# A change to a kernel

A Trainium2 kernel in Tile. Each change is traced through the code before it is run; then its result is given, and at the end why.

## The inputs

From the reference program:

~~~python
D_MODEL = 1024
BATCH = 1
SEQ = 256
DEPTH = 2
GRID_W = 64
CTX_LEN = 256
EPS = 1e-6
F32 = jnp.float32
A_HEADS = 8
A_KV_HEADS = 2
A_GROUP = A_HEADS // A_KV_HEADS
A_HEAD_DIM = 64
A_WINDOW = 128
A_BLOCK = 128
A_SCALE = A_HEAD_DIM ** -0.5
A_Q_W = A_HEADS * A_HEAD_DIM
A_KV_W = A_KV_HEADS * A_HEAD_DIM
ROPE_THETA = 10000.0
ROPE_AXIS_DIM = A_HEAD_DIM // 2
B_HEADS = 4
B_HEAD_DIM = 128
B_W = B_HEADS * B_HEAD_DIM
B_CONV = 5
B_CHUNK = 64
C_HEADS = 4
C_HEAD_DIM = 128
C_W = C_HEADS * C_HEAD_DIM
C_CHUNK = 64
N_BRANCH = 3
BRANCH_WIDTHS = (A_Q_W, B_W, C_W)
MIX_W = A_Q_W + B_W + C_W
D_FF = 2816
N_MOD = 9
IN_WIDTHS = (A_Q_W, A_KV_W, A_KV_W,
             3 * B_W, B_W, 2 * B_HEADS, 2 * B_HEADS,
             C_W, 2 * C_W, C_W, C_W,
             N_BRANCH * D_MODEL)
IN_W = sum(IN_WIDTHS)
kernel_name = "hybrid_gqa_deltanet_hgrn2_dit_block"
_drawn_inputs = setup_inputs
def setup_inputs(seed: int = 0) -> dict:
    key = jax.random.key(seed)
    ks = jax.random.split(key, 20)
    D = D_MODEL
    nrm = lambda k, shape, s: jax.random.normal(k, shape, F32) * s
    dt = jnp.exp(jax.random.uniform(ks[16], (DEPTH, 2, B_HEADS), F32, math.log(1e-3), math.log(1e-1)))
    return {
        "x": nrm(ks[0], (BATCH, SEQ, D), 1.0),
        "c": nrm(ks[1], (BATCH, D), 1.0),
        "ctx": nrm(ks[2], (BATCH, CTX_LEN, D), 1.0),
        "c_ctx": nrm(ks[3], (D,), 1.0),
        "w_ada": nrm(ks[4], (DEPTH, D, N_MOD * D), 0.5 * D ** -0.5),
        "b_ada": nrm(ks[5], (DEPTH, N_MOD * D), 0.02),
        "norm_g": 1.0 + nrm(ks[6], (DEPTH, 3, D), 0.02),
        "w_ffn_gu": nrm(ks[7], (DEPTH, 2, D, 2 * D_FF), D ** -0.5),
        "w_ffn_d": nrm(ks[8], (DEPTH, 2, D_FF, D), D_FF ** -0.5),
        "w_in": nrm(ks[9], (DEPTH, D, IN_W), D ** -0.5),
        "w_branch": nrm(ks[10], (DEPTH, MIX_W, D), A_Q_W ** -0.5),
        "w_out": nrm(ks[11], (DEPTH, D, D), D ** -0.5),
        "a_qk_norm": 1.0 + nrm(ks[12], (DEPTH, 2, A_HEAD_DIM), 0.02),
        "a_sink": nrm(ks[13], (DEPTH, A_HEADS), 0.5),
        "b_conv": nrm(ks[14], (DEPTH, B_CONV, 3 * B_W), B_CONV ** -0.5),
        "b_a_log": jnp.log(jax.random.uniform(ks[15], (DEPTH, 2, B_HEADS), F32, 1.0, 16.0)),
        "b_dt_bias": dt + jnp.log(-jnp.expm1(-dt)),
        "b_norm": 1.0 + nrm(ks[17], (DEPTH, B_HEAD_DIM), 0.02),
        "c_lb": nrm(ks[18], (DEPTH, 2, C_W), 0.1),
        "c_norm": 1.0 + nrm(ks[19], (DEPTH, C_HEAD_DIM), 0.02),
    }
def setup_inputs(seed=0):
    import zlib
    import numpy as np
    out = dict(_drawn_inputs(seed))
    spreads = {}
    factors = {'norm_g': 6.221,
     'a_qk_norm': 8.0,
     'a_sink': 8.0,
     'b_a_log': 4.001,
     'b_norm': 8.0,
     'c_lb': 8.0,
     'c_norm': 8.0}
    for name, (base, spread) in spreads.items():
        noise = np.random.default_rng([zlib.crc32(name.encode()), seed]).standard_normal(out[name].shape)
        drawn = base * np.exp(spread * noise) if base else spread * noise
        out[name] = jnp.asarray(drawn.astype(out[name].dtype))
    for name, factor in factors.items():
        out[name] = (out[name] * factor).astype(out[name].dtype)
    return out
~~~

## The kernel

This version passes the check below. Parts that the changes do not touch are left out, as marked.

~~~python
from collections import deque
from contextlib import ExitStack
import concourse.bass as bass
import concourse.tile as tile
from concourse import mybir
from concourse._compat import with_exitstack
F32 = mybir.dt.float32
F32R = mybir.dt.float32r
BF16 = mybir.dt.bfloat16
AF = mybir.ActivationFunctionType
ALU = mybir.AluOpType
AX = mybir.AxisListType
PSUM = bass.MemoryType.PSUM
P = 128
D = 1024
KT = D // P
S = 256
T = 2 * S
DFF = 2816
NG = DFF // P
NMOD = 9
EPS = 1e-6
HB = 4
US_B0, US_C0, US_A0 = 1.5, 0.5, 1.5
US_B1, US_C1, US_A1 = 1.5, 0.5, 1.5
PS = (4, 4)
US_F = 4.0
NEG = -1e30
O_AQ, O_AK, O_AV = 0, 512, 640
O_B, O_Z, O_BA = 768, 2304, 2816
O_CQ, O_CF, O_CI, O_CO, O_G = 2832, 3344, 4368, 4880, 5392
C_ID, C_GT, C_LE, C_LT, C_GE, C_LV, C_ROPE = 0, 128, 256, 384, 512, 640, 640 + 384
C_NF = C_ROPE + 2 * 64
C_NB = C_NF + 128
C_END = C_NB + 128
# ... lines 36 to 50 left out
        same = (j // (2 * s)) == (i // (2 * s))
# ... lines 52 to 63 left out
def kernel_body(ctx: ExitStack, tc: tile.TileContext, x, c, ctx_in, c_ctx, w_ada, b_ada, norm_g,
# ... lines 65 to 68 left out
    const = ctx.enter_context(tc.tile_pool(name="const", bufs=1))
    hpool = ctx.enter_context(tc.tile_pool(name="hpool", bufs=1))
    wpool = ctx.enter_context(tc.tile_pool(name="wpool", bufs=3))
    spool = ctx.enter_context(tc.tile_pool(name="spool", bufs=2))
    dram = ctx.enter_context(tc.tile_pool(name="dram", bufs=1, space=bass.MemoryType.DRAM))
    pm = ctx.enter_context(tc.tile_pool(name="pm", bufs=PS[0], space=PSUM))
    psmall = ctx.enter_context(tc.tile_pool(name="ps", bufs=PS[1], space=PSUM))
    phase = {}
    uid = [0]
    def nm(s):
        uid[0] += 1
        return f"{s}_{uid[0]}"
    def open_x():
        phase["x"] = ctx.enter_context(ExitStack())
        phase["xp"] = phase["x"].enter_context(tc.tile_pool(name=nm("xp"), bufs=1))
    def xtile(tag, shape=(P, T), bufs=1):
        return phase["xp"].tile(list(shape), F32, tag=tag, name=nm(tag), bufs=bufs)
    def pmm():
        return pm.tile([P, 512], F32, tag="mm", name=nm("mm"))
    def psm():
        return psmall.tile([P, 512], F32, tag="sm", name=nm("sm"))
    def dump(name, ap):
        if name in dbg:
            nc.sync.dma_start(out=dbg[name], in_=ap)
    last_of = {}
    def inorder(key, ins):
        if key in last_of:
            tc.add_manual_dep(ins.ins, last_of[key].name,
                              mybir.DependencyInfo(mybir.DependencyClass.NoSync, mybir.DependencyReason.DATA),
                              reason="slots in program order")
        last_of[key] = ins.ins
        return ins
    mm = nc.tensor.matmul
    act = nc.scalar.activation
    tt = nc.vector.tensor_tensor
    ts = nc.vector.tensor_scalar
    stt = nc.vector.scalar_tensor_tensor
    def bc(ap, axis, shape):
        return ap.unsqueeze(axis).to_broadcast(shape)
    cs = const.tile([P, C_NF], F32, name="cs")
    nc.sync.dma_start(out=cs, in_=cst[:, :C_NF])
    xrow = []
    for src in (ctx_in, x):
        rows = []
        for t in range(2):
            r = wpool.tile([P, D], F32, tag=f"w{'rl'[t]}", name=nm("xr"), padded_shape=[P, 4 * 272])
# ... lines 115 to 117 left out
    ident = cs[:, C_ID:C_ID + P]
# ... lines 119 to 121 left out
    ones = const.tile([P, P], F32, name="ones")
    nc.vector.memset(ones, 1.0)
    identb = const.tile([P, P], BF16, name="identb")
    nc.vector.tensor_copy(out=identb, in_=ident)
    negm = const.tile([P, 2, P], BF16, name="negm")
    cn = spool.tile([P, 2, P], F32, tag="adas", name=nm("cn"), bufs=1)
    nc.sync.dma_start(out=cn, in_=cst[:, C_NF:].rearrange("p (d i) -> p d i", d=2))
    nc.vector.tensor_copy(out=negm, in_=cn)
    lvmi = const.tile([P, 2, 6, 32], mybir.dt.int32, name="lvmi")
    nc.vector.tensor_copy(out=lvmi, in_=lvm)
    def transpose_to(ps, src, k=P):
        nc.tensor.transpose(ps, src, ident[:k, :k])
    vrow = const.tile([84, P], F32, name="vrow")
# ... lines 135 to 140 left out
    vec = const.tile([P, 84], F32, name="vec")
    ps = psm()
    transpose_to(ps[:, :84], vrow, 84)
    nc.vector.tensor_copy(out=vec, in_=ps[:, :84])
    bada, convw = [], []
    for L in range(2):
        r = spool.tile([72, P], F32, tag="vr", name=nm("vr"))
        nc.sync.dma_start(out=r, in_=b_ada[L].rearrange("(k p) -> k p", p=P))
        ps = psm()
        transpose_to(ps[:, :72], r, 72)
        t = const.tile([P, 72], F32, name=nm("bada"))
        nc.vector.tensor_copy(out=t, in_=ps[:, :72])
        bada.append(t)
        r = spool.tile([60, P], F32, tag="vr", name=nm("vr"))
        nc.sync.dma_start(out=r, in_=b_conv[L].rearrange("t (k p) -> (t k) p", p=P))
        ps = psm()
        transpose_to(ps[:, :60], r, 60)
        t = const.tile([P, 60], F32, name=nm("convw"))
        nc.vector.tensor_copy(out=t, in_=ps[:, :60])
        convw.append(t)
    normg = vec[:, 16:64].rearrange("p (l j k) -> p l j k", l=2, j=3)
    csil = const.tile([P, KT, 2], F32, name="csil")
    act(csil[:, :, 0], vec[:, 8:16], AF.Silu)
    act(csil[:, :, 1], vec[:, 0:8], AF.Silu)
    csp = const.tile([P, KT, 32], F32, name="csp")
# ... lines 166 to 168 left out
    lbm = const.tile([P, 4, 8], F32, name="lbm")
# ... lines 170 to 174 left out
    nc.vector.reciprocal(out=lbm[:, 3], in_=lbm[:, 3])
    lb = const.tile([P, 2, 8], F32, name="lb")
# ... lines 177 to 179 left out
    for L in range(2):
        t = const.tile([P, 152], F32, name=nm("small"))
# ... lines 182 to 188 left out
    xt = [xtile(f"x{k}") for k in range(KT)]
    for s_, src in ((0, ctx_in), (1, x)):
# ... lines 191 to 202 left out
    def wload(src, kn, tag="wr"):
        n = src.shape[1]
        r = wpool.tile([P, kn, n], F32, tag=tag, name=nm(tag), bufs=2 if tag == "wa" else 3,
                       padded_shape=[P, 4, 256 if tag == "wa" else 272])
        inorder(tag, nc.sync.dma_start(out=r, in_=src.rearrange("(k p) n -> p k n", p=P)))
        return r
    def wsplit(src, kn):
        return wparts(wload(src, kn), kn, src.shape[1])
    def wparts(r, kn, n):
        hi = wpool.tile([P, kn, n], F32R, tag="wh", name=nm("wh"), padded_shape=[P, 4, 272])
        inorder("wh", nc.scalar.copy(out=hi, in_=r))
        lo = wpool.tile([P, kn, n], F32R, tag="wl", name=nm("wl"), padded_shape=[P, 4, 272])
        inorder("wl", tt(lo, r, hi.bitcast(F32), ALU.subtract))
        return hi, lo
    def wload_parts(src):
        kt = src.shape[0] // P
        for k0 in range(0, kt, 4):
            kn = min(4, kt - k0)
            hi, lo = wsplit(src[k0 * P:(k0 + kn) * P, :], kn)
            yield [(hi[:, k], lo[:, k]) for k in range(kn)]
    def wblock(src):
        return sum(wload_parts(src), [])
    def mm3(ps, w, a, first, last):
        i = mm(ps, w[0], a[0], start=first, stop=False)
        if first:
            inorder("mm", i)
        mm(ps, w[0], a[1], start=False, stop=False)
        mm(ps, w[1], a[0], start=False, stop=last)
    mods = [const.tile([P, 72, 2], F32, name=f"mod{L}") for L in range(2)]
    modA = [const.tile([P, 3, KT, 2], F32, name=f"modA{L}") for L in range(2)]
    modG = [const.tile([P, 3, KT, 2], F32, name=f"modG{L}") for L in range(2)]
    def ada(L, m0, m1, tags=("wa",)):
        n_w = 0
        for m in range(m0, m1):
            for q in range(2):
                ps = psm()
                for hh in range(2):
                    n0 = m * D + q * 512 + hh * 256
                    w = []
                    for k0 in (0, 4):
                        w.append(wload(w_ada[L, k0 * P:(k0 + 4) * P, n0:n0 + 256], 4, tags[n_w % len(tags)]))
                        n_w += 1
                    for k in range(KT):
                        g = k % 4
                        mm(ps[32 * g:32 * g + 32, hh * 256:(hh + 1) * 256], csp[:, k], w[k // 4][:, g],
                           start=(k < 4), stop=(k >= 4))
                    if hh == 0:
                        yield 1.1
                sb = spool.tile([P, 512], F32, tag="adas", name=nm("adas"), bufs=1)
                nc.scalar.copy(out=sb, in_=ps)
                pt = psm()
                for k in range(4):
                    transpose_to(pt[:, k * P:(k + 1) * P], sb[:, k * P:(k + 1) * P])
                av = spool.tile([P, 4, 2], F32, tag="adav", name=nm("adav"))
                nc.vector.tensor_reduce(out=av, in_=pt.rearrange("p (k g s) -> p k s g", k=4, g=4)[:, :, 0:2],
                                        axis=AX.X, op=ALU.add)
                c_ = m * KT + 4 * q
                tt(mods[L][:, c_:c_ + 4], av, bc(bada[L][:, c_:c_ + 4], 2, [P, 4, 2]), ALU.add)
                if q == 0:
                    yield 1.7
            mv = mods[L][:, m * KT:(m + 1) * KT]
            j, kind = divmod(m, 3)
            if kind == 1:
                stt(modA[L][:, j], mv, 1.0, bc(normg[:, L, j], 2, [P, KT, 2]), ALU.add, ALU.mult)
            if kind == 2:
                ts(modG[L][:, j], mv, 0.5 if j != 1 else 1.0, None, ALU.mult)
            yield 1.7
    fillers = deque()
    credit = [0.0]
    class Work:
        def __init__(self, gen):
            self.gen, self.done, self.holds = gen, False, False
        def step(self):
            try:
                cost = next(self.gen)
                self.holds = cost < 0
                return abs(cost)
            except StopIteration:
                self.done, self.holds = True, False
                return 0.0
        def finish(self):
            while not self.done:
                self.step()
    def fill(us):
        credit[0] = min(credit[0] + us, 8.0)
        while fillers and credit[0] > 0:
            credit[0] -= fillers[0].step()
            if fillers[0].done:
                fillers.popleft()
    def settle():
        for w in list(fillers):
            while w.holds:
                w.step()
    def need(works):
        settle()
        for w in works:
            w.finish()
            if w in fillers:
                fillers.remove(w)
    def drive(makers, us):
        active, i = [], 0
        while active or i < len(makers):
            if i < len(makers) and (not active or (len(active) < 2 and active[-1][1])):
                active.append([makers[i](), False])
                i += 1
            for a in list(active):
                try:
                    if next(a[0]) == "mid":
                        a[1] = True
                except StopIteration:
                    active.remove(a)
            fill(us)
    ssq = [None]
    def square(k, c0):
        sq = xtile("sq", bufs=2)
        act(sq[:, c0:], xt[k][:, c0:], AF.Square)
        if k == 0:
            ssq[0] = xtile("ssq")
            nc.vector.tensor_copy(out=ssq[0][:, c0:], in_=sq[:, c0:])
        else:
            tt(ssq[0][:, c0:], ssq[0][:, c0:], sq[:, c0:], ALU.add)
    def norm(L, j, c0):
        nt = (T - c0) // P
        ps = psm()
        for t in range(nt):
            mm(ps[:, t:t + 1], ssq[0][:, c0 + t * P:c0 + (t + 1) * P], ones[:, :1], start=True, stop=True)
        v = spool.tile([P, 4], F32, tag="nv", name=nm("nv"))
        ts(v[:, :nt], ps[:, :nt], 1.0 / D, EPS, ALU.mult, ALU.add)
        nc.vector.reciprocal(out=v[:, :nt], in_=v[:, :nt])
        act(v[:, :nt], v[:, :nt], AF.Sqrt)
        dg = xtile("dg", (P, 4, P))
        tt(dg[:, :nt], bc(ident, 1, [P, nt, P]), bc(v[:, :nt], 2, [P, nt, P]), ALU.mult)
        rs = psm()
        mm(rs[:, :nt * P], ones, dg[:, :nt].rearrange("p t i -> p (t i)"), start=True, stop=True)
        h = []
        for k in range(KT):
            u = xtile("hu", bufs=2)
            tt(u[:, c0:], xt[k][:, c0:], rs[:, :nt * P], ALU.mult)
            for s_ in range(c0 // S, 2):
                sl = slice(s_ * S, (s_ + 1) * S)
                ts(u[:, sl], u[:, sl], modA[L][:, j, k, s_:s_ + 1], mods[L][:, 3 * j * KT + k, s_:s_ + 1],
                   ALU.mult, ALU.add)
            hk = hpool.tile([P, 2, T], F32R, tag=f"h{k}", name=nm("h"))
            nc.scalar.copy(out=hk[:, 0, c0:], in_=u[:, c0:])
            tt(hk[:, 1, c0:], u[:, c0:], hk[:, 0, c0:].bitcast(F32), ALU.subtract)
            h.append(hk)
        return h
    def xadd(k, ps, G, c0):
        for s_ in range(c0 // S, 2):
            sl = slice(s_ * S, (s_ + 1) * S)
            stt(xt[k][:, sl], ps[:, sl], G[:, k, s_:s_ + 1], xt[k][:, sl], ALU.mult, ALU.add)
    def ffn(L, j, f, c0, sqs, us=0.0, between=None):
        def blocks(n0):
            return [wload_parts(w_ffn_gu[L, f, :, o:o + 256]) for o in (n0, DFF + n0)]
        first = blocks(0)
        early = [next(first[0]), next(first[1]), next(first[0])]
        h = norm(L, j, c0)
        if between:
            need([Work(between)])
        if sqs is None:
            xo = xtile("xo", (P, 2, D))
        with ExitStack() as es:
            gp = es.enter_context(tc.tile_pool(name=nm("gp"), bufs=14))
            t0 = 0
            for nh in (12, 10):
                g = []
                for b in range(nh // 2):
# ... lines 370 to 372 left out
                    else:
                        wg, wu = (sum(b, []) for b in blocks(n0))
                    pg, pu = [pmm(), pmm()], [pmm(), pmm()]
                    order = [(k, w, i, ps) for k in range(KT) for w, pss in ((wg, pg), (wu, pu)) for i, ps in enumerate(pss)]
                    if not (t0 == 0 and b == 0):
                        order = [(k, w, i, pss[i]) for i in range(2) for w, pss in ((wg, pg), (wu, pu)) for k in range(KT)]
                    for k, w, i, ps in order:
                        sl = slice(i * P, (i + 1) * P)
                        mm3(ps[:, c0:], (w[k][0][:, sl], w[k][1][:, sl]), (h[k][:, 0, c0:], h[k][:, 1, c0:]),
                            k == 0, k == KT - 1)
                    for i in range(2):
                        sg = gp.tile([P, T], F32, tag="sg", name=nm("sg"), bufs=2)
                        act(sg[:, c0:], pg[i][:, c0:], AF.Silu)
                        gf = gp.tile([P, T], F32, tag="gf", name=nm("gf"), bufs=2)
                        tt(gf[:, c0:], pu[i][:, c0:], sg[:, c0:], ALU.mult)
                        gk = gp.tile([P, 2, T], F32R, tag="g", name=nm("g"))
# ... lines 389 to 391 left out
                    fill(us)
                last = t0 + nh == NG
                for mb in range(4):
                    wd = wblock(w_ffn_d[L, f, t0 * P:(t0 + nh) * P, mb * 256:(mb + 1) * 256])
                    for i in range(2):
                        ps = pmm()
                        sl = slice(i * P, (i + 1) * P)
                        for k in range(nh):
                            mm3(ps[:, c0:], (wd[k][0][:, sl], wd[k][1][:, sl]), (g[k][:, 0, c0:], g[k][:, 1, c0:]),
                                k == 0, k == nh - 1)
                        m = 2 * mb + i
                        xadd(m, ps, modG[L][:, j], c0)
                        if last and sqs:
                            square(m, c0)
                        if last and sqs is None:
                            ps = psm()
                            for t in range(2):
                                transpose_to(ps[:, t * P:(t + 1) * P], xt[m][:, S + t * P:S + (t + 1) * P])
                            nc.scalar.copy(out=xo[:, :, m * P:(m + 1) * P], in_=ps[:, :2 * P].rearrange("p (t i) -> p t i", t=2))
                    if last and sqs is None:
                        sl = slice(mb * 256, (mb + 1) * 256)
                        nc.sync.dma_start(out=out[0, :, sl].rearrange("(t p) n -> p t n", p=P), in_=xo[:, :, sl])
                t0 += nh
    def mixers(L, last):
        c0 = S if last else 0
# ... lines 417 to 419 left out
        wkv = []
        for k0 in (0, 4):
            r = wpool.tile([P, 4, 272], F32, tag="wr", name=nm("wr"))
            inorder("wr", nc.sync.dma_start(out=r[:, :, 0:256], in_=w_in[L, k0 * P:(k0 + 4) * P, O_AK:O_AK + 256].rearrange("(k p) n -> p k n", p=P)))
            inorder("wr", nc.sync.dma_start(out=r[:, :, 256:272], in_=w_in[L, k0 * P:(k0 + 4) * P, O_BA:O_BA + 16].rearrange("(k p) n -> p k n", p=P)))
            hi, lo = wparts(r, 4, 272)
            wkv += [(hi[:, k], lo[:, k]) for k in range(4)]
        h = norm(L, 1, 0)
        need([Work(ada(L, 5, 6))])
        xd = dram.tile([KT, P, T], F32, name=nm("xd"))
        for k in range(KT):
            nc.sync.dma_start(out=xd[k, :, c0:], in_=xt[k][:, c0:])
        gd = dram.tile([3, 4, P, 2, T], F32, name=nm("gd"))
        phase["x"].close()
        sm = small[L]
        es = ctx.enter_context(ExitStack())
        obp = es.enter_context(tc.tile_pool(name=nm("obp"), bufs=1))
        sub = [None, None]
        def open_pool():
            if sub[1]:
                sub[1].close()
            sub[1] = ctx.enter_context(ExitStack())
            sub[0] = sub[1].enter_context(tc.tile_pool(name=nm("bp"), bufs=2))
        def next_op():
            sub[1].close()
            sub[1] = None
            op.append(es.enter_context(tc.tile_pool(name=nm("op"), bufs=1)))
            open_pool()
        def bt(tag, shape=(P, T), dt=F32, bufs=2, pool=None):
            return (pool or sub[0]).tile(list(shape), dt, tag=tag, name=nm(tag), bufs=bufs)
        op = [es.enter_context(tc.tile_pool(name=nm("op"), bufs=1))]
        open_pool()
        def proj(col, emit, cs_=0):
            w = wblock(w_in[L, :, col:col + 256])
            for i in range(2):
                ps = pmm()
                sl = slice(i * P, (i + 1) * P)
                for k in range(KT):
                    mm3(ps[:, cs_:], (w[k][0][:, sl], w[k][1][:, sl]), (h[k][:, 0, cs_:], h[k][:, 1, cs_:]),
                        k == 0, k == KT - 1)
                emit(i, ps)
                yield (5.2 if cs_ == 0 else 2.6) * (-1 if i == 0 else 1)
        def proj_t(col, emit, tiles):
            w = wblock(w_in[L, :, col:col + 256])
            for t in tiles:
                ps = pmm()
                sl = slice(t * P, (t + 1) * P)
                for k in range(KT):
                    mm3(ps[:, :256], (h[k][:, 0, sl], h[k][:, 1, sl]), w[k], k == 0, k == KT - 1)
                emit(t, ps)
                yield 2.6 if t == tiles[-1] else -2.6
        def gates():
            for bi in (1, 2, 0):
                for q in range(4):
                    def eg(i, ps, bi=bi, q=q):
                        gt = bt("gate", pool=obp)
                        act(gt[:, c0:], ps[:, c0:], AF.Sigmoid)
                        nc.gpsimd.dma_start(out=gd[bi, q, :, i, c0:], in_=gt[:, c0:])
                    yield from proj(O_G + bi * D + q * 256, eg, c0)
        def merge(n, o):
            bi = (1, 2, 0)[n]
            ob = []
            for k in range(4):
                t = hpool.tile([P, 2, T], F32R, tag=f"h{k + 4 * (n % 2)}", name=nm("oh"))
                nc.scalar.copy(out=t[:, 0, c0:], in_=o[k][:, c0:])
                tt(t[:, 1, c0:], o[k][:, c0:], t[:, 0, c0:].bitcast(F32), ALU.subtract)
                ob.append(t)
            for q in range(4):
                gt = bt("gm", (P, 2, T))
                nc.sync.dma_start(out=gt[:, :, c0:], in_=gd[bi, q, :, :, c0:])
                n0 = q * 256
                if bi == 0:
                    r = wpool.tile([P, 4, 256], F32, tag="wr", name=nm("wr"))
                    for v in range(2):
                        nc.sync.dma_start(out=r[64 * v:64 * v + 64],
                                          in_=w_branch[L, v * 256:(v + 1) * 256, n0:n0 + 256].rearrange("(k p) n -> p k n", p=64))
                    hi, lo = wparts(r, 4, 256)
                    w = [(hi[:, k], lo[:, k]) for k in range(4)]
                else:
                    w = wblock(w_branch[L, bi * 512:(bi + 1) * 512, n0:n0 + 256])
                for i in range(2):
                    ps = pmm()
                    sl = slice(i * P, (i + 1) * P)
                    for k in range(4):
                        mm3(ps[:, c0:], (w[k][0][:, sl], w[k][1][:, sl]), (ob[k][:, 0, c0:], ob[k][:, 1, c0:]), k == 0, k == 3)
                    m = macc.get(2 * q + i)
                    if n == 0:
                        macc[2 * q + i] = m = bt(f"m{2 * q + i}", bufs=1)
                        tt(m[:, c0:], ps[:, c0:], gt[:, i, c0:], ALU.mult)
                    else:
                        tt(gt[:, i, c0:], ps[:, c0:], gt[:, i, c0:], ALU.mult)
                        nc.gpsimd.tensor_tensor(out=m[:, c0:], in0=m[:, c0:], in1=gt[:, i, c0:], op=ALU.add)
                    yield (2.6 if c0 == 0 else 1.3) * (-1 if i == 0 else 1)
        def head_out(o, gain, zs, res, scale=None):
            sqt = bt("hsq", (P, P), bufs=1)
            ss = bt("hss", (P, 4))
# ... lines 516 to 531 left out
        kraw = bt("kraw", (P, 4, P), bufs=1, pool=obp)
        av = bt("av", (P, 4, P), bufs=1, pool=obp)
        bav = bt("bav", (P, 4, 16), bufs=1)
        pkv = [pmm(), pmm(), pmm(), pmm() if PS[0] > 3 else psm()]
        for k in range(KT):
            for t in range(4):
                sl = slice(t * P, (t + 1) * P)
                mm3(pkv[t][:, :272], (h[k][:, 0, sl], h[k][:, 1, sl]), wkv[k], k == 0, k == KT - 1)
        for t, ps in enumerate(pkv):
            nc.vector.tensor_copy(out=bav[:, t], in_=ps[:, 256:272])
            nc.scalar.copy(out=kraw[:, t], in_=ps[:, 0:P])
            nc.scalar.copy(out=av[:, t], in_=ps[:, P:2 * P])
        beta = bt("beta", (P, 4, 8), bufs=1)
# ... lines 545 to 554 left out
        ps = psm()
# ... lines 556 to 591 left out
        def delta_head(hd, zs):
# ... lines 593 to 611 left out
            DT = bt("DT", (P, 2, 4, P))
# ... lines 613 to 627 left out
            U = bt("U", (P, 2, 4, P))
# ... lines 629 to 643 left out
            Y = bt("Yc", (P, 2, 4, 32))
            X = bt("Xc", (P, 2, 4, 32))
# ... lines 646 to 650 left out
            for lv in range(2, 6):
# ... lines 652 to 669 left out
                X = Xn
                Y = bt("Yc", (P, 2, 4, 32))
                nc.vector.transpose(out=f8(Y), in_=f8(X))
                yield
            YF = bt("YF", (P, 2, 4, P))
# ... lines 675 to 735 left out
            SI = bt("SI", (P, 2, 4, P), bufs=1)
# ... lines 737 to 769 left out
        def silu_emit(tag, lst):
            def emit(i, ps):
                t = bt(tag, bufs=4)
                act(t[:, c0:], ps[:, c0:], AF.Silu)
                lst.append(t)
            return emit
        o_b, o_c = [], []
        zs_b = []
        def b_proj(hp):
            for n, (col, em) in enumerate(((512, 1), (0, 0), (1024, 2))):
                yield from proj(O_B + col + hp * 256, conv_emit(em, hp))
            yield from proj(O_Z + hp * 256, silu_emit("zs", zs_b), c0)
# ... lines 782 to 786 left out
        def mk_b(hd):
            def make():
                if hd == 2:
                    need([bw])
                return delta_head(hd, zs_b[hd])
            return make
# ... lines 793 to 798 left out
            def ecv(t, ps, q=q):
                nc.scalar.copy(out=cv[:, t, q * 256:(q + 1) * 256], in_=ps[:, :256])
            need([Work(proj_t(O_CI + q * 256, ecv, range(4)))])
        def gla_head(hd, qs, fk, zs):
            KK, QQ, TT = [], [], []
# ... lines 804 to 806 left out
            def slot(d, lv):
                n = order.index((d, lv))
                if n % 4 == 0 and n // 4 == len(bank):
                    bank.append(psm().rearrange("p (l t i) -> p l t i", l=4, t=4))
                return bank[n // 4][:, n % 4]
            cc = bt("cc", (P, 4, 32))
            def take(n0, n1):
                for n in range(n0, n1):
                    d, lv = order[n]
                    if n == 0:
                        tt(cc[:, q0:], slot(0, 0)[:, q0:], bc(lvm[:, 0, 0], 1, [P, nq, 32]), ALU.mult)
                    else:
                        nc.vector.copy_predicated(out=cc[:, q0:], mask=bc(lvmi[:, d, lv], 1, [P, nq, 32]), data=slot(d, lv)[:, q0:])
            r32 = lambda b: slice(32 * b, 32 * b + 32)
            for d in range(2):
                f, K = fk[d]
                Q = bt(f"Q{d}")
# ... lines 824 to 833 left out
            for lv in range(7):
# ... lines 835 to 838 left out
                for d in range(2):
                    K, Q = KK[d], QQ[d]
# ... lines 841 to 867 left out
            TC = [TT[d][1][:, T - 8:T - 4] for d in range(2)]
# ... lines 869 to 874 left out
            SI = bt("cS", (P, 2, 4, P), bufs=1)
# ... lines 876 to 905 left out
            def eq(i, ps):
                t = bt("cq", bufs=4)
                act(t[:, c0:], ps[:, c0:], AF.Silu)
                ts(t[:, c0:], t[:, c0:], float(P) ** -0.5, None, ALU.mult)
                qss.append(t)
            yield from proj(O_CQ + hp * 256, eq, c0)
            for d in range(2):
                def ef(i, ps, d=d):
                    f, K = bt(f"cf{d}", bufs=3), bt(f"ck{d}", bufs=3)
                    act(f, ps, AF.Sigmoid)
                    act(K, ps, AF.Sigmoid, scale=-1.0)
                    if L == 1:
                        n = d * 4 + 2 * hp + i
                        l0, l1 = lb[:, 0, n:n + 1], lb[:, 1, n:n + 1]
                        ts(f, f, l1, l0, ALU.mult, ALU.add)
                        ts(K, K, l1, None, ALU.mult)
                    fks[2 * hp + i][d] = (f, K)
# ... lines 923 to 928 left out
        def mk_c(hd):
            def make():
                if hd == 2:
                    need([cw_])
                return gla_head(hd, qss[hd], fks[hd], zs_c[hd])
            return make
# ... lines 935 to 941 left out
            def eqr(t, ps, q=q):
                nc.scalar.copy(out=qraw[t][:, q * 256:(q + 1) * 256], in_=ps[:, :256])
# ... lines 944 to 952 left out
        def qk_norm(src, nh, q, t, dst):
# ... lines 954 to 969 left out
            C, S_ = rt[:, q, t - 2, 0], rt[:, q, t - 2, 1]
# ... lines 971 to 990 left out
        def prep(t):
            qn = bt("qn", (P, 4, 2, 64), bufs=1)
            qk_norm(qraw[t].rearrange("p (h e) -> p h e", h=8), 8, 0, t, qn.rearrange("p g v e -> p v g e"))
            ps = psm()
            for g in range(4):
                transpose_to(ps[:, g * P:(g + 1) * P], qn[:, g].rearrange("p v e -> p (v e)"))
            z = qz[t % 2]
            for v in range(2):
                r = slice(64 * v, 64 * v + 64)
                (nc.vector.tensor_copy if v else nc.scalar.copy)(out=z[r, v], in_=ps[r].rearrange("p (g i) -> p g i", g=4))
            tq[t] = [z, None]
        def att_heads(t, g):
            if t not in tq:
                prep(t)
            z = tq[t][0]
            nk = 4 if t >= 2 else 2
            mx = bt("amx", (P, 4, 2), bufs=4)
            sp = []
            for v in range(2):
                ps = psm()
                mm(ps[:, :nk * P], z[:, v, g], kTt[:, :nk * P], start=True, stop=(t < 2))
                if t == 2:
                    mm(ps[:, 3 * P:], identb, negm[:, 1], start=False, stop=True)
                if t == 3:
                    mm(ps[:, 2 * P:3 * P], identb, negm[:, 0], start=False, stop=True)
                nc.vector.tensor_reduce(out=mx[:, 0, v:v + 1], in_=ps[:, :nk * P], axis=AX.X, op=ALU.max)
                sp.append(ps)
            stt(mx[:, 1], mx[:, 0], 0.125, sink[:, :, g], ALU.mult, ALU.max)
            ts(mx[:, 0], mx[:, 1], -1.0, None, ALU.mult)
            tt(mx[:, 2], sink[:, :, g], mx[:, 1], ALU.subtract)
            act(mx[:, 2], mx[:, 2], AF.Exp)
            prs = []
            for v in range(2):
                pr = bt("apr", bufs=6)
                act(pr[:, :nk * P], sp[v][:, :nk * P], AF.Exp, bias=mx[:, 0, v:v + 1], scale=0.125, accum_out=mx[:, 3, v:v + 1])
                prs.append(pr)
            tt(mx[:, 2], mx[:, 2], mx[:, 3], ALU.add)
            nc.vector.reciprocal(out=mx[:, 2], in_=mx[:, 2])
            for v in range(2):
                ts(prs[v][:, :nk * P], prs[v][:, :nk * P], mx[:, 2, v:v + 1], None, ALU.mult)
            if g == 3 and t + 1 in tch:
                prep(t + 1)
            yield "mid"
            pts = []
            for v in range(2):
                ps = psm()
                for n in range(nk):
                    transpose_to(ps[:, n * P:(n + 1) * P], prs[v][:, n * P:(n + 1) * P])
                pt = bt("apt", (P, 4, P), bufs=4)
                (nc.vector.tensor_copy if v else nc.scalar.copy)(out=pt[:, :nk].rearrange("p n i -> p (n i)"), in_=ps[:, :nk * P])
                pts.append(pt)
            yield
            if g == 0:
                tq[t][1] = pmm()
            po = tq[t][1]
            for n in range(nk):
                for v in range(2):
                    mm(po[64 * v:64 * v + 64, g * P:(g + 1) * P], av[:, n, v * 64:(v + 1) * 64], pts[v][:, n],
                       start=(n == 0), stop=(n == nk - 1))
            if g == 3:
                nc.scalar.copy(out=o_a[:, :, t * P:(t + 1) * P], in_=po.rearrange("p (g i) -> p g i", g=4))
            yield
        macc = {}
        fillers.append(Work(merge(0, o_b)))
        fillers.append(Work(merge(1, o_c)))
        fillers.append(Work(ada(L, 6, 8)))
        if L == 0:
            fillers.append(Work(ada(1, 0, 2)))
        drive([lambda t=t, g=g: att_heads(t, g) for t in tch for g in range(4)], (US_A0, US_A1)[L])
        oa = [o_a[:, g] for g in range(4)]
        for i in range(4):
            dump(f"oa{L}_{i}", oa[i][:, c0:])
        need(list(fillers))
        need([Work(merge(2, oa))])
        mh = []
        for k in range(KT):
            hk = hpool.tile([P, 2, T], F32R, tag=f"h{k}", name=nm("h"))
            nc.scalar.copy(out=hk[:, 0, c0:], in_=macc[k][:, c0:])
            tt(hk[:, 1, c0:], macc[k][:, c0:], hk[:, 0, c0:].bitcast(F32), ALU.subtract)
            mh.append(hk)
# ... lines 1071 to 1073 left out
        for k in range(KT):
            xt[k] = xtile(f"x{k}")
            nc.sync.dma_start(out=xt[k][:, c0:], in_=xd[k, :, c0:])
        for q in range(4):
            w = wblock(w_out[L, :, q * 256:(q + 1) * 256])
            for i in range(2):
                ps = pmm()
                sl = slice(i * P, (i + 1) * P)
                for k in range(KT):
                    mm3(ps[:, c0:], (w[k][0][:, sl], w[k][1][:, sl]), (mh[k][:, 0, c0:], mh[k][:, 1, c0:]), k == 0, k == KT - 1)
                xadd(2 * q + i, ps, modG[L][:, 1], c0)
                square(2 * q + i, c0)
    def layer(L):
        last = L == 1
        if L == 0:
            for k in range(KT):
                square(k, 0)
            need([Work(ada(0, 0, 2, ("wa", "wa", "wr", "wh", "wl")))])
            fillers.append(Work(ada(0, 2, 5)))
        else:
            fillers.append(Work(ada(1, 3, 5)))
        ffn(L, 0, 0, 0, True, US_F, ada(1, 2, 3) if last else None)
        need(list(fillers))
        if stop == f"ffn{L}":
            return True
        mixers(L, last)
        if stop == f"mix{L}":
            return True
        ffn(L, 2, 1, S if last else 0, None if last else True, 0.0, ada(L, 8, 9))
    for L in range(2):
        for k in range(KT):
            dump(f"x{L}_{k}", xt[k])
        if layer(L):
# ... lines 1107 to 1109 left out
_INS = ['x', 'c', 'ctx', 'c_ctx', 'w_ada', 'b_ada', 'norm_g', 'w_ffn_gu', 'w_ffn_d', 'w_in', 'w_branch', 'w_out',
        'a_qk_norm', 'a_sink', 'b_conv', 'b_a_log', 'b_dt_bias', 'b_norm', 'c_lb', 'c_norm']
_OUTS = [((1, 256, 1024), 'float32')]
def kernel(**inputs):
# ... lines 1114 to 1120 left out
    for name in _INS:
        a = _np.ascontiguousarray(inputs[name])
        arrays[f"in_{name}_dram"] = a
        args.append(nc.dram_tensor(f"in_{name}_dram", a.shape, _mybir.dt.from_np(a.dtype), kind="ExternalInput").ap())
    a = consts()
    arrays["const_dram"] = a
    args.append(nc.dram_tensor("const_dram", a.shape, _mybir.dt.from_np(a.dtype), kind="ExternalInput").ap())
    for i, (shape, dtype) in enumerate(_OUTS):
        dt = _mybir.dt.from_np(_np.dtype(dtype))
        args.append(nc.dram_tensor(f"out_{i}_dram", shape, dt, kind="ExternalOutput").ap())
# ... lines 1131 to 1136 left out
~~~

## The check

Each version is built for the chip and then run in the instruction-level simulator with its race detector on. The run must end, and the outputs must be finite and agree with the reference within bounds. A version can fail by a data race, a semaphore race, a deadlock, NaN or inf, wrong values, a read of memory that it has not written, or a refusal by the build. The simulator fills memory that was never written with NaN and refuses most reads of bytes that still belong to an earlier tile. Tile gives a tile its slot at its first write; tiles of one tag take their slots in the order in which the code first writes them, while other ready work may be reordered; a deadlock over slots is found when the kernel is built. The race detector takes semaphore waits and drains, with what follows from them, as order. Queue order serves between TensorE's matmuls and transposes, except in the row-tile case below; on another engine it does not order a compute instruction's write after an earlier compute instruction's read, whatever the distance. It also counts as data races, when nothing orders them, two engines on one PSUM bank and 32-partition quadrant, reads included; two matmuls from different row tiles of one tiling mode into one bank and quadrant; and two Pool instructions in which different Q7 cores both read or both write the same 16 partitions, the cores being counted from each operand's start partition. A wait on an engine's compute instruction covers its earlier compute instructions. Most reads of SBUF or PSUM bytes last written under another tensor's name are refused, padding included.

## Change 1, to the kernel above

~~~diff
--- before.py
+++ after.py
@@ -231,41 +231,41 @@
     mods = [const.tile([P, 72, 2], F32, name=f"mod{L}") for L in range(2)]
     modA = [const.tile([P, 3, KT, 2], F32, name=f"modA{L}") for L in range(2)]
     modG = [const.tile([P, 3, KT, 2], F32, name=f"modG{L}") for L in range(2)]
-    def ada(L, m0, m1, tags=("wa",)):
+    def mods_of(m0, m1):
+        return [(m, q) for m in range(m0, m1) for q in range(2)]
+    def ada(L, parts, tags=("wa",)):
         n_w = 0
-        for m in range(m0, m1):
-            for q in range(2):
-                ps = psm()
-                for hh in range(2):
-                    n0 = m * D + q * 512 + hh * 256
-                    w = []
-                    for k0 in (0, 4):
-                        w.append(wload(w_ada[L, k0 * P:(k0 + 4) * P, n0:n0 + 256], 4, tags[n_w % len(tags)]))
-                        n_w += 1
-                    for k in range(KT):
-                        g = k % 4
-                        mm(ps[32 * g:32 * g + 32, hh * 256:(hh + 1) * 256], csp[:, k], w[k // 4][:, g],
-                           start=(k < 4), stop=(k >= 4))
-                    if hh == 0:
-                        yield 1.1
-                sb = spool.tile([P, 512], F32, tag="adas", name=nm("adas"), bufs=1)
-                nc.scalar.copy(out=sb, in_=ps)
-                pt = psm()
-                for k in range(4):
-                    transpose_to(pt[:, k * P:(k + 1) * P], sb[:, k * P:(k + 1) * P])
-                av = spool.tile([P, 4, 2], F32, tag="adav", name=nm("adav"))
-                nc.vector.tensor_reduce(out=av, in_=pt.rearrange("p (k g s) -> p k s g", k=4, g=4)[:, :, 0:2],
-                                        axis=AX.X, op=ALU.add)
-                c_ = m * KT + 4 * q
-                tt(mods[L][:, c_:c_ + 4], av, bc(bada[L][:, c_:c_ + 4], 2, [P, 4, 2]), ALU.add)
-                if q == 0:
-                    yield 1.7
-            mv = mods[L][:, m * KT:(m + 1) * KT]
+        for m, q in parts:
+            ps = psm()
+            for hh in range(2):
+                n0 = m * D + q * 512 + hh * 256
+                w = []
+                for k0 in (0, 4):
+                    w.append(wload(w_ada[L, k0 * P:(k0 + 4) * P, n0:n0 + 256], 4, tags[n_w % len(tags)]))
+                    n_w += 1
+                for k in range(KT):
+                    g = k % 4
+                    mm(ps[32 * g:32 * g + 32, hh * 256:(hh + 1) * 256], csp[:, k], w[k // 4][:, g],
+                       start=(k < 4), stop=(k >= 4))
+                if hh == 0:
+                    yield 1.1
+            sb = spool.tile([P, 512], F32, tag="adas", name=nm("adas"), bufs=1)
+            nc.scalar.copy(out=sb, in_=ps)
+            pt = psm()
+            for k in range(4):
+                transpose_to(pt[:, k * P:(k + 1) * P], sb[:, k * P:(k + 1) * P])
+            av = spool.tile([P, 4, 2], F32, tag="adav", name=nm("adav"))
+            nc.vector.tensor_reduce(out=av, in_=pt.rearrange("p (k g s) -> p k s g", k=4, g=4)[:, :, 0:2],
+                                    axis=AX.X, op=ALU.add)
+            c_ = m * KT + 4 * q
+            mv = mods[L][:, c_:c_ + 4]
+            tt(mv, av, bc(bada[L][:, c_:c_ + 4], 2, [P, 4, 2]), ALU.add)
             j, kind = divmod(m, 3)
+            kq = slice(4 * q, 4 * q + 4)
             if kind == 1:
-                stt(modA[L][:, j], mv, 1.0, bc(normg[:, L, j], 2, [P, KT, 2]), ALU.add, ALU.mult)
+                stt(modA[L][:, j, kq], mv, 1.0, bc(normg[:, L, j, kq], 2, [P, 4, 2]), ALU.add, ALU.mult)
             if kind == 2:
-                ts(modG[L][:, j], mv, 0.5 if j != 1 else 1.0, None, ALU.mult)
+                ts(modG[L][:, j, kq], mv, 0.5 if j != 1 else 1.0, None, ALU.mult)
             yield 1.7
     fillers = deque()
     credit = [0.0]
@@ -312,51 +312,70 @@
                 except StopIteration:
                     active.remove(a)
             fill(us)
-    ssq = [None]
-    def square(k, c0):
-        sq = xtile("sq", bufs=2)
-        act(sq[:, c0:], xt[k][:, c0:], AF.Square)
+    H = [hpool.tile([P, 2, T], F32R, name=f"h{k}") for k in range(KT)]
+    ssq = [None, None]
+    def cols(s_):
+        return slice(s_ * S, (s_ + 1) * S)
+    def square(k, s_):
+        sq = xtile("sq", (P, S), bufs=4)
+        act(sq, xt[k][:, cols(s_)], AF.Square)
         if k == 0:
-            ssq[0] = xtile("ssq")
-            nc.vector.tensor_copy(out=ssq[0][:, c0:], in_=sq[:, c0:])
+            ssq[s_] = xtile("ssq", (P, S), bufs=2)
+            nc.vector.tensor_copy(out=ssq[s_], in_=sq)
         else:
-            tt(ssq[0][:, c0:], ssq[0][:, c0:], sq[:, c0:], ALU.add)
-    def norm(L, j, c0):
-        nt = (T - c0) // P
+            tt(ssq[s_], ssq[s_], sq, ALU.add)
+    def rms(s_):
         ps = psm()
-        for t in range(nt):
-            mm(ps[:, t:t + 1], ssq[0][:, c0 + t * P:c0 + (t + 1) * P], ones[:, :1], start=True, stop=True)
-        v = spool.tile([P, 4], F32, tag="nv", name=nm("nv"))
-        ts(v[:, :nt], ps[:, :nt], 1.0 / D, EPS, ALU.mult, ALU.add)
-        nc.vector.reciprocal(out=v[:, :nt], in_=v[:, :nt])
-        act(v[:, :nt], v[:, :nt], AF.Sqrt)
-        dg = xtile("dg", (P, 4, P))
-        tt(dg[:, :nt], bc(ident, 1, [P, nt, P]), bc(v[:, :nt], 2, [P, nt, P]), ALU.mult)
+        for t in range(2):
+            mm(ps[:, t:t + 1], ssq[s_][:, t * P:(t + 1) * P], ones[:, :1], start=True, stop=True)
+        v = spool.tile([P, 2], F32, tag="nv", name=nm("nv"))
+        ts(v, ps[:, :2], 1.0 / D, EPS, ALU.mult, ALU.add)
+        nc.vector.reciprocal(out=v, in_=v)
+        act(v, v, AF.Sqrt)
+        dg = xtile("dg", (P, 2, P), bufs=2)
+        tt(dg, bc(ident, 1, [P, 2, P]), bc(v, 2, [P, 2, P]), ALU.mult)
         rs = psm()
-        mm(rs[:, :nt * P], ones, dg[:, :nt].rearrange("p t i -> p (t i)"), start=True, stop=True)
-        h = []
-        for k in range(KT):
-            u = xtile("hu", bufs=2)
-            tt(u[:, c0:], xt[k][:, c0:], rs[:, :nt * P], ALU.mult)
-            for s_ in range(c0 // S, 2):
-                sl = slice(s_ * S, (s_ + 1) * S)
-                ts(u[:, sl], u[:, sl], modA[L][:, j, k, s_:s_ + 1], mods[L][:, 3 * j * KT + k, s_:s_ + 1],
-                   ALU.mult, ALU.add)
-            hk = hpool.tile([P, 2, T], F32R, tag=f"h{k}", name=nm("h"))
-            nc.scalar.copy(out=hk[:, 0, c0:], in_=u[:, c0:])
-            tt(hk[:, 1, c0:], u[:, c0:], hk[:, 0, c0:].bitcast(F32), ALU.subtract)
-            h.append(hk)
-        return h
-    def xadd(k, ps, G, c0):
-        for s_ in range(c0 // S, 2):
-            sl = slice(s_ * S, (s_ + 1) * S)
-            stt(xt[k][:, sl], ps[:, sl], G[:, k, s_:s_ + 1], xt[k][:, sl], ALU.mult, ALU.add)
-    def ffn(L, j, f, c0, sqs, us=0.0, between=None):
+        mm(rs[:, :S], ones, dg.rearrange("p t i -> p (t i)"), start=True, stop=True)
+        return rs
+    def modulate(L, j, s_, rs, k0=0, k1=KT):
+        sl = cols(s_)
+        for k in range(k0, k1):
+            u = xtile("hu", (P, S), bufs=4)
+            tt(u, xt[k][:, sl], rs[:, :S], ALU.mult)
+            ts(u, u, modA[L][:, j, k, s_:s_ + 1], mods[L][:, 3 * j * KT + k, s_:s_ + 1], ALU.mult, ALU.add)
+            nc.scalar.copy(out=H[k][:, 0, sl], in_=u)
+            tt(H[k][:, 1, sl], u, H[k][:, 0, sl].bitcast(F32), ALU.subtract)
+    def norm(L, j, streams):
+        for s_ in streams:
+            modulate(L, j, s_, rms(s_))
+    def xadd(k, ps, G, s_):
+        sl = cols(s_)
+        stt(xt[k][:, sl], ps[:, sl], G[:, k, s_:s_ + 1], xt[k][:, sl], ALU.mult, ALU.add)
+    def pair(w, a, streams, c0, after, split):
+        pss = [pmm(), pmm()]
+        for sl, ss in ([(cols(s_), (s_,)) for s_ in streams] if split else [(slice(c0, T), streams)]):
+            for i, ps in enumerate(pss):
+                for k in range(len(w)):
+                    mm3(ps[:, sl], (w[k][0][:, i * P:(i + 1) * P], w[k][1][:, i * P:(i + 1) * P]),
+                        (a[k][:, 0, sl], a[k][:, 1, sl]), k == 0, k == len(w) - 1)
+                for s_ in ss:
+                    after(i, ps, s_)
+    def ffn(L, j, f, c0, sqs, us=0.0, between=None, start=False):
+        streams = (0, 1) if c0 == 0 else (1,)
         def blocks(n0):
             return [wload_parts(w_ffn_gu[L, f, :, o:o + 256]) for o in (n0, DFF + n0)]
         first = blocks(0)
-        early = [next(first[0]), next(first[1]), next(first[0])]
-        h = norm(L, j, c0)
+        early = [] if start else [next(first[0]), next(first[1]), next(first[0])]
+        if start:
+            rs = [rms(s_) for s_ in streams]
+            for q in range(2):
+                need([Work(ada(0, ((0, q), (1, q)), ("wa", "wa", "wr") if q else ("wa", "wa", "wr", "wh", "wl")))])
+                if not early:
+                    early = [next(first[0]), next(first[1]), next(first[0])]
+                for s_ in streams:
+                    modulate(L, j, s_, rs[s_], 4 * q, 4 * q + 4)
+        else:
+            norm(L, j, streams)
         if between:
             need([Work(between)])
         if sqs is None:
@@ -373,12 +392,14 @@
                     else:
                         wg, wu = (sum(b, []) for b in blocks(n0))
                     pg, pu = [pmm(), pmm()], [pmm(), pmm()]
-                    order = [(k, w, i, ps) for k in range(KT) for w, pss in ((wg, pg), (wu, pu)) for i, ps in enumerate(pss)]
-                    if not (t0 == 0 and b == 0):
-                        order = [(k, w, i, pss[i]) for i in range(2) for w, pss in ((wg, pg), (wu, pu)) for k in range(KT)]
-                    for k, w, i, ps in order:
+                    if n0 == 0:
+                        order = [(k, w, i, ps, cl) for cl in ([slice(0, T)] if start else map(cols, streams)) for k in range(KT)
+                                 for w, pss in ((wg, pg), (wu, pu)) for i, ps in enumerate(pss)]
+                    else:
+                        order = [(k, w, i, pss[i], slice(c0, T)) for i in range(2) for w, pss in ((wg, pg), (wu, pu)) for k in range(KT)]
+                    for k, w, i, ps, cl in order:
                         sl = slice(i * P, (i + 1) * P)
-                        mm3(ps[:, c0:], (w[k][0][:, sl], w[k][1][:, sl]), (h[k][:, 0, c0:], h[k][:, 1, c0:]),
+                        mm3(ps[:, cl], (w[k][0][:, sl], w[k][1][:, sl]), (H[k][:, 0, cl], H[k][:, 1, cl]),
                             k == 0, k == KT - 1)
                     for i in range(2):
                         sg = gp.tile([P, T], F32, tag="sg", name=nm("sg"), bufs=2)
@@ -393,21 +414,17 @@
                 last = t0 + nh == NG
                 for mb in range(4):
                     wd = wblock(w_ffn_d[L, f, t0 * P:(t0 + nh) * P, mb * 256:(mb + 1) * 256])
-                    for i in range(2):
-                        ps = pmm()
-                        sl = slice(i * P, (i + 1) * P)
-                        for k in range(nh):
-                            mm3(ps[:, c0:], (wd[k][0][:, sl], wd[k][1][:, sl]), (g[k][:, 0, c0:], g[k][:, 1, c0:]),
-                                k == 0, k == nh - 1)
+                    def after(i, ps, s_):
                         m = 2 * mb + i
-                        xadd(m, ps, modG[L][:, j], c0)
+                        xadd(m, ps, modG[L][:, j], s_)
                         if last and sqs:
-                            square(m, c0)
+                            square(m, s_)
                         if last and sqs is None:
                             ps = psm()
                             for t in range(2):
                                 transpose_to(ps[:, t * P:(t + 1) * P], xt[m][:, S + t * P:S + (t + 1) * P])
                             nc.scalar.copy(out=xo[:, :, m * P:(m + 1) * P], in_=ps[:, :2 * P].rearrange("p (t i) -> p t i", t=2))
+                    pair(wd, g, streams, c0, after, last and mb == 3)
                     if last and sqs is None:
                         sl = slice(mb * 256, (mb + 1) * 256)
                         nc.sync.dma_start(out=out[0, :, sl].rearrange("(t p) n -> p t n", p=P), in_=xo[:, :, sl])
@@ -424,8 +441,8 @@
             inorder("wr", nc.sync.dma_start(out=r[:, :, 256:272], in_=w_in[L, k0 * P:(k0 + 4) * P, O_BA:O_BA + 16].rearrange("(k p) n -> p k n", p=P)))
             hi, lo = wparts(r, 4, 272)
             wkv += [(hi[:, k], lo[:, k]) for k in range(4)]
-        h = norm(L, 1, 0)
-        need([Work(ada(L, 5, 6))])
+        norm(L, 1, (0, 1))
+        h = H
         xd = dram.tile([KT, P, T], F32, name=nm("xd"))
         for k in range(KT):
             nc.sync.dma_start(out=xd[k, :, c0:], in_=xt[k][:, c0:])
@@ -480,7 +497,7 @@
             bi = (1, 2, 0)[n]
             ob = []
             for k in range(4):
-                t = hpool.tile([P, 2, T], F32R, tag=f"h{k + 4 * (n % 2)}", name=nm("oh"))
+                t = H[k + 4 * (n % 2)]
                 nc.scalar.copy(out=t[:, 0, c0:], in_=o[k][:, c0:])
                 tt(t[:, 1, c0:], o[k][:, c0:], t[:, 0, c0:].bitcast(F32), ALU.subtract)
                 ob.append(t)
@@ -533,10 +550,11 @@
         av = bt("av", (P, 4, P), bufs=1, pool=obp)
         bav = bt("bav", (P, 4, 16), bufs=1)
         pkv = [pmm(), pmm(), pmm(), pmm() if PS[0] > 3 else psm()]
-        for k in range(KT):
-            for t in range(4):
-                sl = slice(t * P, (t + 1) * P)
-                mm3(pkv[t][:, :272], (h[k][:, 0, sl], h[k][:, 1, sl]), wkv[k], k == 0, k == KT - 1)
+        for s_ in range(2):
+            for k in range(KT):
+                for t in (2 * s_, 2 * s_ + 1):
+                    sl = slice(t * P, (t + 1) * P)
+                    mm3(pkv[t][:, :272], (h[k][:, 0, sl], h[k][:, 1, sl]), wkv[k], k == 0, k == KT - 1)
         for t, ps in enumerate(pkv):
             nc.vector.tensor_copy(out=bav[:, t], in_=ps[:, 256:272])
             nc.scalar.copy(out=kraw[:, t], in_=ps[:, 0:P])
@@ -1053,21 +1071,18 @@
         macc = {}
         fillers.append(Work(merge(0, o_b)))
         fillers.append(Work(merge(1, o_c)))
-        fillers.append(Work(ada(L, 6, 8)))
+        fillers.append(Work(ada(L, mods_of(6, 8 if last else 9))))
         if L == 0:
-            fillers.append(Work(ada(1, 0, 2)))
+            fillers.append(Work(ada(1, mods_of(0, 2))))
         drive([lambda t=t, g=g: att_heads(t, g) for t in tch for g in range(4)], (US_A0, US_A1)[L])
         oa = [o_a[:, g] for g in range(4)]
         for i in range(4):
             dump(f"oa{L}_{i}", oa[i][:, c0:])
         need(list(fillers))
         need([Work(merge(2, oa))])
-        mh = []
         for k in range(KT):
-            hk = hpool.tile([P, 2, T], F32R, tag=f"h{k}", name=nm("h"))
-            nc.scalar.copy(out=hk[:, 0, c0:], in_=macc[k][:, c0:])
-            tt(hk[:, 1, c0:], macc[k][:, c0:], hk[:, 0, c0:].bitcast(F32), ALU.subtract)
-            mh.append(hk)
+            nc.scalar.copy(out=H[k][:, 0, c0:], in_=macc[k][:, c0:])
+            tt(H[k][:, 1, c0:], macc[k][:, c0:], H[k][:, 0, c0:].bitcast(F32), ALU.subtract)
         sub[1].close()
         es.close()
         open_x()
@@ -1076,30 +1091,30 @@
             nc.sync.dma_start(out=xt[k][:, c0:], in_=xd[k, :, c0:])
         for q in range(4):
             w = wblock(w_out[L, :, q * 256:(q + 1) * 256])
-            for i in range(2):
-                ps = pmm()
-                sl = slice(i * P, (i + 1) * P)
-                for k in range(KT):
-                    mm3(ps[:, c0:], (w[k][0][:, sl], w[k][1][:, sl]), (mh[k][:, 0, c0:], mh[k][:, 1, c0:]), k == 0, k == KT - 1)
-                xadd(2 * q + i, ps, modG[L][:, 1], c0)
-                square(2 * q + i, c0)
+            def after(i, ps, s_):
+                xadd(2 * q + i, ps, modG[L][:, 1], s_)
+                square(2 * q + i, s_)
+            pair(w, H, (0, 1) if c0 == 0 else (1,), c0, after, q == 3)
     def layer(L):
         last = L == 1
         if L == 0:
-            for k in range(KT):
-                square(k, 0)
-            need([Work(ada(0, 0, 2, ("wa", "wa", "wr", "wh", "wl")))])
-            fillers.append(Work(ada(0, 2, 5)))
+            for s_ in range(2):
+                for k in range(KT):
+                    square(k, s_)
+            fillers.append(Work(ada(0, mods_of(2, 6))))
         else:
-            fillers.append(Work(ada(1, 3, 5)))
-        ffn(L, 0, 0, 0, True, US_F, ada(1, 2, 3) if last else None)
+            fillers.append(Work(ada(1, mods_of(2, 6))))
+        ffn(L, 0, 0, 0, True, US_F, None, L == 0)
         need(list(fillers))
         if stop == f"ffn{L}":
             return True
         mixers(L, last)
         if stop == f"mix{L}":
             return True
-        ffn(L, 2, 1, S if last else 0, None if last else True, 0.0, ada(L, 8, 9))
+        if last:
+            ffn(L, 2, 1, S, None, 0.0, ada(1, mods_of(8, 9)))
+        else:
+            ffn(L, 2, 1, 0, True)
     for L in range(2):
         for k in range(KT):
             dump(f"x{L}_{k}", xt[k])
~~~

### Trace

1. The hunks, in order.
   - `ada` takes a list of `(m, q)` parts. It writes 4-column quarters of `mods`, `modA` and `modG`. Tags are `wa`/`wr`/`wh`/`wl`, `adas`, `adav` and PSUM `sm`.
   - `H` is eight persistent `[P, 2, T]` F32R tiles in `hpool`. `square`, `rms`, `modulate`, `norm` and `xadd` work per 256-column stream. `sq` and `hu` have 4 slots; `ssq` and `dg` have 2.
   - `pair` replaces the two-`pmm` loops and has a split mode. `ffn` gains `start`.
   - The first gate/up block may run as two column halves.
   - `mixers` drops `ada(L, 5, 6)`. `merge` and the `w_out` stage write `H`. The `pkv` loop is reordered.
   - `layer` moves modulation parts between fillers.

2. Naming of `H`. Could eight tiles without a `tag` share one slot of `bufs=1`? The accepted line `mods = [const.tile([P, 72, 2], F32, name=f"mod{L}") ...]` makes two live tiles the same way in a `bufs=1` pool, so distinct names give distinct slots. Bytes per partition are 8 × 4096, as for the old `h{k}` tags.

3. Space in `xp`. Old: `sq` 2×2048, `ssq` 2048, `dg` 2048, `hu` 2×2048, total 12288 bytes. New: 4×1024, 2×1024, 2×1024, 4×1024, total 12288. There is no growth.

4. Every modulation value must be written in code before it is read.
   - Layer 0 start, q=0: parts (0,0) and (1,0) write `mods` columns 0:4 and 8:12, and `modA[:, 0, 0:4]`. `modulate(..., 0, 4)` reads k=0..3. q=1 covers k=4..7.
   - `modG[0][:, 0]` (m=2) is a filler. The first `fill(4.0)` steps through 1.1, 1.7, 1.1, 1.7; credit before the fourth step is 0.1, so that step runs, and the `ts` for q=1 precedes its yield. Six fills precede the first `xadd`.
   - Layer 1: credit can start a few microseconds negative, but six fills add up to 24 against a need of 5.6. So m=2 is traced before the first down block, although `between` is now None.
   - m=3..5 end at `need(list(fillers))` before `mixers`, so `modA[:, 1]` and `modG[:, 1]` are ready.
   - m=6..8 for layer 0 are filler parts ended by `need(list(fillers))`. Layer 1 has m=8 in `between`. m=0,1 of layer 1 come from the layer-0 filler.
   All reads have a writer.

5. Weight slots in the start path. q=0 makes eight loads: wa, wa, wr, wh, wl, wa, wa, wr. Then `early` takes three `wr`, three `wh` and three `wl`. Could q=1 block on `wh`/`wl`, which gate/up holds until its matmuls? Its tags are `("wa", "wa", "wr")`. The `wr` slots free when `wparts` has read them; of the slots that q=0 takes, its outputs need only the one `wh` and the one `wl`, which q=0's own matmuls release. No cycle forms.

6. PSUM `sm` slots in the start path. `rms(0)` and `rms(1)` write ps, rs, ps, rs: four slots. The two `ps` free after `ts(v, ps[:, :2], ...)`, while both `rs` stay until q=1's `modulate`. `ada` then uses one `ps` and one `pt`; the next `ps` reuses the slot freed by `nc.scalar.copy(out=sb, in_=ps)`, and the next `pt` the slot freed by `tensor_reduce`. Two slots suffice. The queued filler has not begun, so it holds none.

7. Accumulation flags with split banks. The Trainium skill's PSUM page says that `first_mm` clears the bits of the whole 2 KiB bank on the written quadrants. In `pair` split, columns 0:256 of `pss[0]` finish k=0..nh-1 before columns 256:512 start. The clear then touches only a finished group, and data survive. The first gate/up block runs all k for `cols(0)` over four banks, then for `cols(1)`: one open group per bank at a time. With `start` the slice is `0:T`, a single group. The sums are right.

8. Bank sharing between engines. In split mode `after(0, pss[0], 0)` has VectorE reading columns 0:256 while TensorE will later write columns 256:512 of the same bank. The same skill page calls same bank × quadrant access by two engines a collision, at disjoint columns too. Both accesses name one PSUM tile, and Tile's bank tracking serializes a same-bank pair of two engines within a tensor, so the second-half matmul waits for `xadd`. Besides the finished columns of `ps`, `xadd` needs only `modG` and `xt`, which do not depend on that matmul, so the wait ends.

9. `pm` slots. Gate/up holds 4 of 4; `pair` holds 2. Both `pss` tiles are first written in list order, through `inorder("mm", i)`. In `pkv` the order is tiles 0, 1, then 2, 3, the order of creation; all eight `wkv` entries are already loaded.

10. `ssq` rotation. In non-split passes the order is `square(0, 0)`, `square(0, 1)`: two tiles in two slots, the earlier ones being read out by the previous `rms`. At mb=3 the order is m=6, 7 of stream 0, then m=6, 7 of stream 1; k==0 does not recur. For c0=256 only `ssq[1]` is built, and `rms(1)` is the only reader. After the pool reopens, q=0 rebuilds it before any add.

11. Overwriting `H` in place. Does `merge(0)` overwrite `H[0..3]` while a projection must still read it? The `merge` fillers are appended after the printed projections; the omitted ones (partly left out) had to precede the old tile of the same tag for that single slot to rotate. Tile's access history orders the ACT and DVE writes after the TensorE reads. `merge(2)` rewrites `H[0..3]` after the `merge(0)` matmuls, and the `macc` loop rewrites all eight after `merge(2)`. Bytes are always written and read under one name.

12. Columns of `H` in layer 1. `norm(L, 1, (0, 1))` fills both streams for keys and values. Later writes and reads start at 256. No stale half is used.

13. Operands. `stt(modA[L][:, j, kq], mv, 1.0, bc(normg[:, L, j, kq], 2, [P, 4, 2]))` has matching `[P, 4, 2]` shapes. `dg` is `[P, 2, P]`, flattened to 256 columns, and its matmul fills `rs[:, :S]`. `pair` takes `len(w)` = 12, 10 or 8, equal to the entries used in `a`. `map(cols, streams)` is the outermost iterable and is consumed once.

14. Removed `need([Work(ada(L, 5, 6))])`: its value now arrives in step 4, and no filler is held there, since `need(list(fillers))` emptied the queue. Adding m=8 to the layer-0 attention filler repeats the pattern of m=6,7, one `sm` bank across a yield, with three left for `att_heads`, whose banks are consumed inside one step.

15. Forecast: no fault was found. The riskiest new access is the VectorE read of one half of a bank before TensorE writes the other half in `pair`; it is closed by both going through the same `ps` tile, which Tile orders by bank. Remaining doubt lies in omitted lines that touch `hpool`. The version should pass.

Verdict before the run: it passes the check (chance of passing: 88 in 100).

### Result

The version passed the check.

## Why change 1 passed

A near version deadlocked:

~~~text
DeadlockException: Deadlock detected!
Tile wh_77_360 (needed by I-361, InstDMACopy from kernel.py::207) is waiting for a slot of tag 'wh' of pool 'wpool' (bufs=3); all of that tag's slots are held by wh_57_307, wh_60_313, wh_63_319.
Tile wl_82_381 (needed by I-382, InstDMACopy from kernel.py::207) is waiting for a slot of tag 'wl' of pool 'wpool' (bufs=3); all of that tag's slots are held by wl_58_309, wl_61_315, wl_64_321.
Tile hu_93_436 (needed by I-437, InstTensorTensor from kernel.py::344) is waiting for a slot of tag 'hu' of pool 'xp_21' (bufs=4); all of that tag's slots are held by hu_89_416, hu_90_421, hu_91_426, hu_92_431.
[cut]
~~~

From that version to this one:

~~~diff
--- before.py
+++ after.py
@@ -366,9 +366,11 @@
             return [wload_parts(w_ffn_gu[L, f, :, o:o + 256]) for o in (n0, DFF + n0)]
         first = blocks(0)
-        early = [next(first[0]), next(first[1]), next(first[0])]
+        early = [] if start else [next(first[0]), next(first[1]), next(first[0])]
         if start:
             rs = [rms(s_) for s_ in streams]
             for q in range(2):
-                need([Work(ada(0, ((0, q), (1, q)), ("wa", "wa", "wr", "wh", "wl")))])
+                need([Work(ada(0, ((0, q), (1, q)), ("wa", "wa", "wr") if q else ("wa", "wa", "wr", "wh", "wl")))])
+                if not early:
+                    early = [next(first[0]), next(first[1]), next(first[0])]
                 for s_ in streams:
                     modulate(L, j, s_, rs[s_], 4 * q, 4 * q + 4)
@@ -392,8 +394,6 @@
                     pg, pu = [pmm(), pmm()], [pmm(), pmm()]
                     if n0 == 0:
-                        order = [(k, w, i, ps, cols(s_)) for s_ in streams for k in range(KT)
+                        order = [(k, w, i, ps, cl) for cl in ([slice(0, T)] if start else map(cols, streams)) for k in range(KT)
                                  for w, pss in ((wg, pg), (wu, pu)) for i, ps in enumerate(pss)]
-                        if start:
-                            order.sort(key=lambda o: o[0] // 4)
                     else:
                         order = [(k, w, i, pss[i], slice(c0, T)) for i in range(2) for w, pss in ((wg, pg), (wu, pu)) for k in range(KT)]
~~~

The place most likely to break was the layer-0 start, where modulation weights and gate/up weights share the `wr`, `wh` and `wl` slots, three each.

In the near version `early` was taken first. Its three blocks took all three `wh` and all three `wl` slots. They are released only by the first gate/up matmuls, which need `H`. `H` needs `modulate`, which needs `modA` and `mods`, and those need `ada`, whose tags included `wh` and `wl`. The message shows it: the DMA into `wh_77` waits on `wh_57`, `wh_60`, `wh_63`, the one into `wl_82` on three `wl` tiles, and `hu_93` waits because four `hu` tiles are held, likely by `modulate` steps lacking their modulation.

Two edits in the first hunk bear on these slots, and the first of them breaks the cycle shown; the second hunk, which drops the `order.sort`, does not touch it. `early = [] if start else [...]` with `if not early:` puts the gate/up blocks after q=0's loads. `("wa", "wa", "wr") if q else (...)` keeps q=1 off `wh` and `wl`.

The deciding rule is that a slot returns only after its tile's last reader, and tiles of one tag are first written in code order. Its second half comes from the check's statement; the message shows the slots held. The earlier kernel ran its `ada(0, 0, 2, ...)` wholly before `ffn`, so nothing held those slots.

On a chip. No chip run of this version is shown, and a pass in the simulator leaves that open.

The trace in hindsight. Step 5 decided it: it has q=0's loads before `early`, the order that the near version lacked; it also asked whether q=1 could block on `wh`/`wl` and closed that with the tag tuple.

Three statements are loose or false, and none changes the forecast. Step 1 says "4-column quarters"; with two values of `q` over eight columns they are halves. Step 4's "need of 5.6" is the sum of the four yields 1.1, 1.7, 1.1, 1.7, whereas the last part's write comes before its final yield, so less suffices. Step 12 says "Later writes and reads start at 256"; in layer 1 `proj(O_B + col + hp * 256, conv_emit(em, hp))` and `proj_t(O_CI + q * 256, ecv, range(4))` still read `H` from column 0, which `norm(L, 1, (0, 1))` has filled, so no stale half is read.

The pass settles the doubt over omitted `hpool` lines for this checker. Step 11 inferred the omitted projections' order rather than reading it.

To carry over. When weight loads borrow slots of a tag whose tiles wait for a later stage, and that later stage depends on them, check that the borrowing loads come first in code order or avoid that tag.
